# A change to a kernel

A Trainium2 kernel in Tile for eight cores. Each change is traced through the code before it is run; then its result is given, and at the end why.

## The inputs

From the reference program:

~~~python
D_MODEL = 1024
BATCH = 1
SEQ = 1024
DEPTH = 1
MIX_WIDTH = D_MODEL
RET_HEADS = 4
RET_DK = MIX_WIDTH // (2 * RET_HEADS)
RET_DV = MIX_WIDTH // (2 * RET_HEADS)
RET_WIDTH = RET_HEADS * RET_DV
RET_CHUNK = 128
DIFF_HEADS = 4
DIFF_DQK = MIX_WIDTH // (4 * DIFF_HEADS)
DIFF_DV = 2 * DIFF_DQK
DIFF_WIDTH = DIFF_HEADS * DIFF_DV
Q_BLOCK = 128
IN_SPLITS = [RET_HEADS * RET_DK, RET_HEADS * RET_DK, RET_WIDTH, RET_WIDTH,
             DIFF_HEADS * 2 * DIFF_DQK, DIFF_HEADS * 2 * DIFF_DQK, DIFF_WIDTH]
IN_COLS = sum(IN_SPLITS)
IN_OFFSETS = [int(o) for o in np.cumsum(IN_SPLITS)[:-1]]
PEER_HEADS = 8
PEER_TOPK = 16
N_KEYS = 128
N_EXPERTS = N_KEYS * N_KEYS
PEER_DQ = 256
PEER_TOKEN_BLOCK = 128
RMS_EPS = 1e-6
NEG_INF = -1e30
kernel_name = "hybrid_retnet_diffattn_peer"
_drawn_inputs = setup_float32
def setup_float32(seed: int = 0) -> dict:
    key = jax.random.key(0)
    ks = jax.random.split(key, 13)
    f = jnp.float32
    x = jax.random.normal(ks[0], (BATCH, SEQ, D_MODEL), f)
    norm_mix_g = 1.0 + 0.02 * jax.random.normal(ks[1], (DEPTH, D_MODEL), f)
    w_in = jax.random.normal(ks[2], (DEPTH, D_MODEL, IN_COLS), f) * D_MODEL ** -0.5
    diff_lambda = 0.1 * jax.random.normal(ks[3], (DEPTH, 4, DIFF_DQK), f)
    diff_subln_g = 1.0 + 0.02 * jax.random.normal(ks[4], (DEPTH, DIFF_DV), f)
    w_out = jax.random.normal(ks[5], (DEPTH, MIX_WIDTH, D_MODEL), f) * MIX_WIDTH ** -0.5
    norm_ffn_g = 1.0 + 0.02 * jax.random.normal(ks[6], (DEPTH, D_MODEL), f)
    peer_wq = jax.random.normal(ks[7], (DEPTH, D_MODEL, PEER_HEADS * PEER_DQ), f) * D_MODEL ** -0.5
    peer_subkeys = jax.random.normal(ks[8], (DEPTH, PEER_HEADS, 2, N_KEYS, PEER_DQ // 2), f) * (PEER_DQ // 2) ** -0.5
    peer_u = jax.random.normal(ks[9], (DEPTH, N_EXPERTS, D_MODEL), f) * D_MODEL ** -0.5
    peer_v = jax.random.normal(ks[10], (DEPTH, N_EXPERTS, D_MODEL), f) * PEER_TOPK ** -0.5
    final_norm_g = 1.0 + 0.02 * jax.random.normal(ks[11], (D_MODEL,), f)
    return {"x": x, "norm_mix_g": norm_mix_g, "w_in": w_in, "diff_lambda": diff_lambda,
            "diff_subln_g": diff_subln_g, "w_out": w_out, "norm_ffn_g": norm_ffn_g,
            "peer_wq": peer_wq, "peer_subkeys": peer_subkeys, "peer_u": peer_u,
            "peer_v": peer_v, "final_norm_g": final_norm_g}
def setup_float32(seed=0):
    import zlib
    import numpy as np
    out = dict(_drawn_inputs(seed))
    spreads = {}
    factors = {'diff_lambda': 7.069, 'diff_subln_g': 4.006, 'norm_ffn_g': 9.808, 'final_norm_g': 8.041}
    for name, (base, spread) in spreads.items():
        noise = np.random.default_rng([zlib.crc32(name.encode()), seed]).standard_normal(out[name].shape)
        drawn = base * np.exp(spread * noise) if base else spread * noise
        out[name] = __import__('jax').numpy.asarray(drawn.astype(out[name].dtype))
    for name, factor in factors.items():
        out[name] = (out[name] * factor).astype(out[name].dtype)
    return out
def setup_inputs():
    return {k: jnp.asarray(v).astype(jnp.bfloat16) for k, v in setup_float32(0).items()}
~~~

## The kernel

This version passes the check below. Parts that the changes do not touch are left out, as marked.

~~~python
from contextlib import ExitStack
import numpy as np
import ml_dtypes
import concourse.bass as bass
import concourse.tile as tile
from concourse import mybir
from concourse.replica_groups import get_hbm_peer
F32 = mybir.dt.float32
F16 = mybir.dt.float16
BF = mybir.dt.bfloat16
U16 = mybir.dt.uint16
OP = mybir.AluOpType
AF = mybir.ActivationFunctionType
AX = mybir.AxisListType
GROUPS = [list(range(8))]
SEG = [16 // (a + 1) for a in range(16)]
START = np.cumsum([0] + SEG)[:16]
NCAND = sum(SEG)
BIGNEG = -3.0e38
def input_shard_spec():
    return {}
def _tables():
    r = np.arange(128)
    m = np.arange(128)
    dmask = np.zeros((8, 128, 2, 4, 128), np.float64)
    causal = np.zeros((8, 128, 2, 128), np.float32)
    causT = np.zeros((8, 128, 2, 128), np.float32)
    kpos = np.zeros((8, 2, 9, 512), np.float64)
    qrow = np.zeros((9, 4, 2, 64), np.float64)
    qrow[0] = 1.0
    for b in range(4):
        qrow[1 + 2 * b, b, 0] = 60000.0
        qrow[2 + 2 * b, b, 1] = 60000.0
    for c in range(8):
        h, p = c // 2, c % 2
        lg = np.log1p(-(2.0 ** (-5.0 - h)))
        slope = 2.0 ** (-8.0 * (h + 1) / 4)
        koff = [128 * (r // 64) + 64 * (p if u == 0 else 1 - p) + r % 64 for u in range(2)]
        qoff = 128 * (m // 64) + 64 * p + m % 64
        for u in range(2):
            for d in range(4):
                dist = 256 * d + qoff[None, :] - koff[u][:, None]
                dmask[c, :, u, 3 - d, :] = np.where(dist >= 0, np.exp(lg * np.maximum(dist, 0)), 0.0) * 128.0 ** -0.5
            causal[c, :, u, :] = np.where(qoff[:, None] >= koff[u][None, :], 0.0, -1e30)
            causT[c, :, u, :] = causal[c, :, u, :].T
            kpos[c, u, 0] = slope * (256 * np.arange(4)[:, None] + koff[u][None, :]).reshape(-1)
        krow = kpos[c, 1].reshape(9, 4, 2, 64)
        for b in range(4):
            krow[1 + 2 * b, b, 1] = -60000.0
            if p == 0:
                krow[1 + 2 * b, b, 0] = -60000.0
                krow[2 + 2 * b, b, 1] = -60000.0
    startx = np.broadcast_to(START[1:, None], (15, 16))
    dstartx = np.broadcast_to(np.diff(START)[:, None], (15, 16))
    iota16 = np.broadcast_to(np.arange(16)[:, None], (16, 16))
    dec = np.concatenate([startx.reshape(-1), dstartx.reshape(-1), iota16.reshape(-1)])
    return dict(
        dmask=dmask.astype(np.float16),
        causal=np.stack([causal[:, :, 0], causT[:, :, 0]], 2).astype(ml_dtypes.bfloat16),
        rows=np.stack([kpos[:, 0], kpos[:, 1], np.broadcast_to(qrow.reshape(1, 9, 512), (8, 9, 512))], 2).astype(np.float16),
        blk8=(m[:, None] // 8 == m[None, :] // 8).astype(ml_dtypes.bfloat16),
        blk4=(m[:64, None] // 4 == m[None, :64] // 4).astype(np.float32),
        rep4=(np.arange(4)[:, None] == m[None, :64] % 4).astype(ml_dtypes.bfloat16),
        rep8=(np.arange(8)[:, None] == m[None, :] % 8).astype(ml_dtypes.bfloat16),
        ones=np.ones((128, 128), np.float16),
        idf=np.eye(128).astype(np.float16),
        idb=np.eye(128).astype(ml_dtypes.bfloat16),
        iotax=np.broadcast_to(np.arange(128)[None, :, None], (128, 128, 16)).astype(np.float16),
        dec=np.broadcast_to(dec[None], (128, dec.size)).astype(np.float16),
    )
def kernel(tc, ins, outs):
    nc = tc.nc
    tab = {k: nc.inline_tensor(np.ascontiguousarray(v), name="tab_" + k) for k, v in _tables().items()}
    x, w_in, w_out, wq = ins["x"], ins["w_in"], ins["w_out"], ins["peer_wq"]
    out = outs[0]
    ET = mybir.EngineType
    spid = nc.sync.snap(nc.sync.partition_id())
    spar = nc.sync.snap(spid % 2)
    shead = nc.sync.snap(spid // 2)
    V, S, G, T = nc.vector, nc.scalar, nc.gpsimd, nc.tensor
    K = 1024
    def xchg(dst, src, stream, rearrange=None, repeat=None):
        with tc.collective(replica_groups=GROUPS, shared_outs=[dst], sems=1, stream=stream) as cc:
            (recv,) = cc.sems
            inc = cc.remote_dma_broadcast_einops(dst, src, remote_sem=recv, rearrange=rearrange, repeat=repeat)
            cc.wait_inc(recv, inc, acquire=[dst])
    with ExitStack() as es:
        cst = es.enter_context(tc.sbuf_pool(name="cst", bufs=1))
# ... lines 89 to 92 left out
        def bt(shape, dt, off, name):
            return big.tile(shape, dt, offset=int(off), name=name)
        def pa(shape, dt, name):
            return pools[0].tile(shape, dt, name=name, tag="a")
        def pb(shape, dt, name):
            return pools[1].tile(shape, dt, name=name, tag="b")
        idf = cst.tile([128, 128], F16, name="idf")
        idb = cst.tile([128, 128], BF, name="idb")
        gmix = cst.tile([128, 8], BF, name="gmix")
        gffn = cst.tile([128, 8], BF, name="gffn")
        xt = [bt([128, 2, 1024], BF, (96 + 4 * q) * K, f"x{q}") for q in range(2)]
        xv = x[0].rearrange("(i e two r) d -> e two r i d", e=2, two=2, r=64)
        def load_x(hf):
            for e in range(2):
                nc.sync.dma_start(
                    out=xt[hf][64 * e:64 * e + 64, :, :],
                    in_=xv[e, bass.ds(spar, 1), :, 2 * hf:2 * hf + 2, :].rearrange("o r i d -> (o r) i d"))
        win = {s: bt([128, 8, 128], BF, (112 + 2 * z) * K, f"win{s}") for z, s in enumerate((1, 5, 0, 4))}
        wvg = bt([128, 8, 3, 128], BF, 120 * K, "wvg")
# ... lines 112 to 115 left out
        def load_w(s):
            return nc.sync.dma_start(out=wdst[s], in_=wv[s, :, :, bass.ds(shead, 1), :].rearrange("p k o c -> p k (o c)"))
        nc.scalar.dma_start(out=idb[:], in_=tab["idb"][:, :])
        nc.scalar.dma_start(out=gmix[:], in_=ins["norm_mix_g"][0].rearrange("(k p) -> p k", p=128), allow_slow_non_contiguous=True)
        wrm = cst.tile([128, 1], F32, name="wrm")
        G.memset(wrm[:], 0.0)
        epsT = cst.tile([128, 2], F32, name="epsT")
        G.memset(epsT[:, 0:1], 1e-6)
        G.memset(epsT[:, 1:2], 4e-6)
        def table(func, src=None):
            S.activation(out=wrm[:], in_=wrm[:] if src is None else src, func=func, scale=0.0, bias=epsT[:, 0:1])
        def rstd(dst, src, scale, bias):
            S.activation(out=dst, in_=src, func=AF.Sqrt, scale=scale, bias=bias)
            V.reciprocal(out=dst, in_=dst)
        table(AF.Sqrt)
        ones = cst.tile([128, 128], F16, name="ones")
        load_x(0)
        load_x(1)
        load_w(5)
        nc.sync.dma_start(out=idf[:], in_=tab["idf"][:, :])
        load_w(4)
        nc.sync.dma_start(out=ones[:], in_=tab["ones"][:, :])
        load_w(1)
        load_w(0)
        kq = bt([128, 2, 3, 512], F16, 129 * K, "kq")
        kA, kB = ([kq[:, z, u, :] for u in range(2)] for z in range(2))
        qA, qB = kq[:, 0, 2, :], kq[:, 1, 2, :]
        G.memset(kq[64:128, 0, :, :], 0.0)
        G.memset(kq[0:64, 1, :, :], 0.0)
        G.memset(kq[96:97, 0, 0:2, :], 1.0)
        G.memset(kq[32:33, 1, 0:2, :], 1.0)
        vv = [bt([128, 4, 2, 130], F16, 138 * K + 2304 * u, f"vv{u}") for u in range(2)]
        G.memset(vv[0][:, :, :, 128:130], 1.0)
        nmw = [[bt([128, 128], F16, 183 * K + 1024 + 256 * (4 * z + i), f"nmw{z}{i}") for i in range(4)] for z in range(2)]
        for z in range(2):
            for i in range(4):
                G.memset(nmw[z][i][:], 0.0)
        rsrc = tab["rows"][bass.ds(spid, 1), :, :, :].rearrange("o p u j -> (o p) u j")
        nc.sync.dma_start(out=kq[64:73, 0, :, :], in_=rsrc)
        nc.sync.dma_start(out=kq[0:9, 1, :, :], in_=rsrc)
        causal = bt([128, 2, 128], BF, 128 * K, "causal")
        nc.sync.dma_start(out=causal[:], in_=tab["causal"][bass.ds(spid, 1), :, :, :].rearrange("o p z j -> (o p) z j"))
        for z in (2, 6):
            load_w(z)
        dmask = bt([128, 2, 4, 128], F16, 126 * K, "dmask")
        dl = cst.tile([128, 4, 64], BF, name="dl")
        gsub = cst.tile([128, 1], BF, name="gsub")
        def load_misc():
            first = nc.sync.dma_start(out=dl[:], in_=ins["diff_lambda"][0:1, :, :].to_broadcast([128, 4, 64]))
            nc.sync.dma_start(out=gsub[:], in_=ins["diff_subln_g"][0].rearrange("(p o) -> p o", o=1), allow_slow_non_contiguous=True)
            nc.sync.dma_start(out=gffn[:], in_=ins["norm_ffn_g"][0].rearrange("(k p) -> p k", p=128), allow_slow_non_contiguous=True)
            nc.sync.dma_start(out=dmask[:], in_=tab["dmask"][bass.ds(spid, 1), :, :, :, :].rearrange("o p u d m -> (o p) u d m"))
            return first
        gmf = cst.tile([128, 8], F32, name="gmf")
        V.tensor_copy(out=gmf[:], in_=gmix[:])
        ss4 = cst.tile([128, 4], F32, name="ss4")
        rs4 = cst.tile([128, 4], F32, name="rs4")
        rs4h = cst.tile([128, 4], F32, name="rs4h")
        xT = bt([128, 8, 512], F16, 145 * K, "xT")
        rB = bt([128, 512], F32, 165 * K, "rB")
        wz = bt([128, 512], BF, 155 * K, "wz")
        V.memset(wz[:], 0.0)
        def warm(n, l=None, r=None, pool=None):
            ps = (pool or pa)([128, 512], F32, "warm")
            for _ in range(n):
                T.matmul(ps[:], l if l is not None else wz[:, 0:128], r if r is not None else wz[:], start=True, stop=True)
        def rewarm(n, pool=None):
            warm(n, ones[:], dmask[:, 0, :, :].rearrange("p d m -> p (d m)"), pool)
        def xpose(hf):
            for z in range(2):
                ps = (pb if hf == 0 else pa)([128, 4, 2, 128], BF, f"pt{hf}{z}")
                for k in range(4):
                    for j in range(2):
                        kt = 4 * z + k
                        T.transpose(ps[:, k, j, :], xt[hf][:, j, kt * 128:(kt + 1) * 128], idb[:])
                cols = slice(hf * 256, (hf + 1) * 256)
                if z == 0 or hf == 0:
                    V.tensor_tensor(out=xT[:, 4 * z:4 * z + 4, cols], in0=ps[:].rearrange("p k j m -> p k (j m)"), in1=gmf[:, 4 * z:4 * z + 4].unsqueeze(2).to_broadcast([128, 4, 256]), op=OP.mult)
                else:
                    for k in range(4):
                        S.activation(out=xT[:, 4 + k, cols], in_=ps[:, k, :, :].rearrange("p j m -> p (j m)"), func=AF.Copy, scale=gmf[:, 4 + k:5 + k])
        def norm_sq(js):
            for j in js:
                src = xt[j // 2][:, j % 2, :]
                junk = bt([128, 1024], BF, (167 + 2 * (j % 2)) * K, f"junk{j}")
                if j != 2:
                    S.activation(out=junk[:], in_=src, func=AF.Square, accum_out=ss4[:, j:j + 1])
                else:
                    V.scalar_tensor_tensor(out=junk[:], in0=src, scalar=1.0, in1=src, op0=OP.mult, op1=OP.mult, accum_out=ss4[:, j:j + 1])
        def norms():
            rstd(rs4[:], ss4[:], 1.0 / 1024, epsT[:, 0:1])
            table(AF.Exp, ss4[:, 0:1])
            V.tensor_scalar(out=rs4h[:], in0=rs4[:], scalar1=0.5, scalar2=None, op0=OP.mult)
        def norm_rows():
            pr = pa([128, 4, 128], F32, "prB")
            for j in range(4):
                dg = sm.tile([128, 128], F16, name="dg", bufs=4)
                V.tensor_scalar(out=dg[:], in0=idf[:], scalar1=rs4[:, j:j + 1], scalar2=None, op0=OP.mult)
                T.matmul(pr[:, j, :], ones[:], dg[:], start=True, stop=True)
            S.activation(out=rB[:], in_=pr[:].rearrange("p j m -> p (j m)"), func=AF.Copy)
        kr = [bt([128, 512], F16, (135 + u) * K, f"kr{u}") for u in range(2)]
        qr = bt([128, 512], F16, 137 * K, "qr")
        sil = bt([128, 4, 128], F32, 143 * K, "sil")
        def proj_mm(s, kts, ps=None):
            if ps is None:
                ps = pa([128, 512], F32, "pp")
            for kt in kts:
                T.matmul(ps[:], win[s][:, kt, :], xT[:, kt, :], start=kt == 0, stop=kt == 7)
            return ps
        def proj_half(s, ps, hf):
            for kt in range(8):
                c = slice(hf * 256, hf * 256 + 256)
                T.matmul(ps[:, c], win[s][:, kt, :], xT[:, kt, c], start=kt == 0, stop=kt == 7)
        def proj_ev(s, ps):
            if s == 1:
                return V.tensor_tensor(out=kr[0][:], in0=ps[:], in1=rB[:], op=OP.mult)
            elif s == 0:
                V.tensor_tensor(out=qr[:], in0=ps[:], in1=rB[:], op=OP.mult)
            elif s == 5:
                V.tensor_tensor(out=kA[0][0:64, :], in0=ps[0:64, :], in1=rB[0:64, :], op=OP.mult)
                return V.tensor_tensor(out=kB[0][64:128, :], in0=ps[64:128, :], in1=rB[64:128, :], op=OP.mult)
            else:
                V.scalar_tensor_tensor(out=qA[0:64, :], in0=ps[0:64, :], scalar=0.125, in1=rB[0:64, :], op0=OP.mult, op1=OP.mult)
                V.scalar_tensor_tensor(out=qB[64:128, :], in0=ps[64:128, :], scalar=0.125, in1=rB[64:128, :], op0=OP.mult, op1=OP.mult)
        def proj_vg(b):
            ps = pb([128, 384], F32, "pp")
            for kt in range(8):
                T.matmul(ps[:], xT[:, kt, b * 128:(b + 1) * 128], wvg[:, kt, :, :].rearrange("p s c -> p (s c)"), start=kt == 0, stop=kt == 7)
            vlast = S.activation(out=vv[0][:, b, :, 0:128], in_=ps[:, 0:256].rearrange("p (s c) -> p s c", s=2), func=AF.Copy, scale=rs4[:, b:b + 1])
            th = sm.tile([128, 128], F32, name="th", bufs=2)
            rg = sm.tile([128, 128], F32, name="rg", bufs=2)
            S.activation(out=th[:], in_=ps[:, 256:384], func=AF.Tanh, scale=rs4h[:, b:b + 1])
            S.activation(out=rg[:], in_=ps[:, 256:384], func=AF.Copy, scale=rs4[:, b:b + 1])
            def late():
                V.scalar_tensor_tensor(out=sil[:, b, :], in0=th[:], scalar=1.0, in1=rg[:], op0=OP.add, op1=OP.mult)
            return vlast, late
        ysend = bt([128, 8, 2, 64], F16, 161 * K, "ysend")
        yrecv = bt([128, 2, 8, 64], F16, 163 * K, "yrecv")
        nlam = cst.tile([128, 1], F32, name="nlam")
        gsf = cst.tile([128, 1], F32, name="gsf")
        PT, smk = {}, {}
        halves = ((qA, kA, 96), (qB, kB, 32))
        def blk(i):
            return slice(i * 128, (i + 1) * 128)
        psS = {}
        def att_s(i, z):
            n = i + 1
            q_, k_, row = halves[z]
            ps = psS[i, z] = pa([128, 2, 512], F32, "psS")
            for u in range(2):
                T.matmul(ps[:, u, 0:n * 128], q_[:, blk(i)], k_[u][:, 0:n * 128], start=True, stop=u == 1)
                if u == 0:
                    T.matmul(ps[:, u, blk(i)], idb[:], causal[:, 0, :], start=False, stop=True)
            with nc.allow_low_precision("row max rounded to fp16"):
                V.tensor_reduce(out=nmw[z][i][:, row:row + 1], in_=ps[:, :, 0:n * 128], axis=AX.XY, op=OP.max, negate=True)
        def att_p(i, z):
            q_, k_, row = halves[z]
            pn = psS[i, z][:, 0, 0:128]
            T.matmul(pn, nmw[z][i][:], idf[:], start=True, stop=True)
            S.activation(out=q_[row:row + 1, blk(i)], in_=psS[i, z][row:row + 1, 0, 0:128], func=AF.Copy)
        def att_t(i, z):
            n = i + 1
            q_, k_, row = halves[z]
            ps = pa([128, 2, 4, 128], F32, "psT")
            for u in range(2):
                for kb in range(n):
                    T.matmul(ps[:, u, kb, :], k_[u][:, blk(kb)], q_[:, blk(i)], start=True, stop=kb != i or u == 1)
                    if kb == i and u == 0:
                        T.matmul(ps[:, u, kb, :], idb[:], causal[:, 1, :], start=False, stop=True)
            PT[i, z] = bt([128, 2, 4, 128], F16, (96 + 4 * i + 2 * z) * K, f"PT{i}{z}")
            S.activation(out=PT[i, z][:, :, 0:n, :], in_=ps[:, :, 0:n, :], func=AF.Exp)
        def att_r(i, us=(0, 1)):
            n = i + 1
            if us[0] == 0:
                smk[i] = bt([128, 2, 4, 128], F16, (145, 147, 167, 169)[i] * K, f"smk{i}")
            for u in us:
                ps = pb([128, 4, 128], F32, "pr")
                for kb in range(n):
                    T.matmul(ps[:, kb, :], kr[u][:, blk(kb)], qr[:, blk(i)], start=True, stop=True)
                V.tensor_tensor(out=smk[i][:, u, 0:n, :], in0=ps[:, 0:n, :], in1=dmask[:, u, 3 - i:4, :], op=OP.mult)
        class PoView:
            def __init__(self, r, d):
                self.r, self.d = r, d
            def __getitem__(self, k):
                p, z, c = k
                if isinstance(z, slice):
                    return self.d[p, z.start - 1:z.stop - 1, c]
                return self.d[p, z - 1, c] if z else self.r[p, c]
        pos = {}
        def att_av(i):
            late = i < 2
            if late:
                po = PoView(pb([128, 130], F32, "por"), pa([128, 2, 130], F32, "pod"))
            else:
                po = pb([128, 3, 130], F32, "po")
            kbs = [(u, kb) for u in range(2) for kb in range(i + 1)]
            for z in range(3):
                w = 129
                for t, (u, kb) in enumerate(kbs):
                    lhs = smk[i] if z == 0 else PT[i, z - 1]
                    T.matmul(po[:, z, 0:w], lhs[:, u, kb, :], vv[u][:, kb, min(z, 1), 0:w], start=t == 0, stop=t == len(kbs) - 1)
            if late:
                pos[i] = po
# ... lines 319 to 325 left out
        yy = [sm.tile([128, 2, 2, 128], F16, name="yy", bufs=2) for _ in range(2)]
        ssr = cst.tile([128, 4], F32, name="ssr")
        ssd = cst.tile([128, 4], F32, name="ssd")
        def jk():
            return sm.tile([128, 128], F16, name="jk", bufs=3)[:]
        def zrec(i):
            rz = sm.tile([128, 2], F32, name="rz", bufs=4)
            V.reciprocal(out=rz[:].unsqueeze(2), in_=pos[i][:, 1:3, 128:129])
            return rz
        def zlam(rz):
            V.tensor_tensor(out=rz[:, 1:2], in0=rz[:, 1:2], in1=nlam[:], op=OP.mult)
        def ret_sq(i):
            S.activation(out=jk(), in_=pos[i][:, 0, 0:128], func=AF.Square, accum_out=ssr[:, i:i + 1])
        def norm_a3():
            ret_sq(3)
            rz = zrec(3)
            zlam(rz)
            dy = pos[3][:, 1, 0:128]
            S.activation(out=dy, in_=dy, func=AF.Copy, scale=rz[:, 0:1])
            V.scalar_tensor_tensor(out=dy, in0=pos[3][:, 2, 0:128], scalar=rz[:, 1:2], in1=dy, op0=OP.mult, op1=OP.add)
        def norm_a2():
            rz = zrec(2)
            zlam(rz)
            dy, d2 = pos[2][:, 1, 0:128], pos[2][:, 2, 0:128]
            G.tensor_scalar(out=dy, in0=dy, scalar1=rz[:, 0:1], scalar2=None, op0=OP.mult)
            G.tensor_scalar(out=d2, in0=d2, scalar1=rz[:, 1:2], scalar2=None, op0=OP.mult)
            G.tensor_tensor(out=dy, in0=dy, in1=d2, op=OP.add)
        def root(t, sc, b):
            S.activation(out=t[:], in_=t[:], func=AF.Sqrt, scale=sc, bias=epsT[:, b:b + 1])
# ... lines 355 to 384 left out
        def att_yT():
            pt = {(0, 0): pa([128, 2, 2, 128], F16, "pt0")}
            pt[0, 1] = pt[0, 0]
            for k in (1, 0):
# ... lines 389 to 392 left out
            def dst(g, k):
                return ysend[:, 4 * g:4 * g + 4, k, :].rearrange("p (j s) m -> p j s m", j=2)
            def src(g, k):
                return (pt[0, 0][:, k] if g == 0 else pt[g, k][:]).rearrange("p j (s m) -> p j s m", s=2)
# ... lines 397 to 400 left out
        uT = [bt([128, 8, 128], BF, 2 * K * (e + 4), f"uT{e}") for e in range(16)]
        uview = ins["peer_u"][0]
        un = {}
        def load_u(e1):
            un[e1] = bt([128, 1024], BF, (155, 157, 159, 171, 173, 175, 177, 179, 181, 120, 122, 165, 167, 169, 171, 173)[e1] * K, f"un{e1}")
            return nc.sync.dma_start(out=un[e1][:], in_=uview[bass.ds(spid * 2048 + e1 * 128, 128), :])
        def upose(e1, eng=None, late=False, pool=None):
            pt = (pool or pb)([128, 8, 128], BF, "pu")
            for kt in range(8):
                T.transpose(pt[:, kt, :], un[e1][:, kt * 128:(kt + 1) * 128], idb[:])
            eng = eng or ("a" if e1 % 2 else "v")
            def evac():
                if eng == "a":
                    S.activation(out=uT[e1][:], in_=pt[:], func=AF.Copy)
                else:
                    V.tensor_copy(out=uT[e1][:], in_=pt[:])
            if late:
                return evac
            evac()
        with tc.manual_schedule(engines={ET.PE, ET.Activation, ET.DVE}):
            warm(9)
            norm_sq((0, 1))
            xpose(0)
            xpose(1)
            norm_sq((2, 3))
            p5 = pa([128, 512], F32, "pp")
            proj_half(5, p5, 0)
            norms()
        gfp = cst.tile([128, 128], BF, name="gfp")
        g8 = cst.tile([8, 128], BF, name="g8")
        rep8 = cst.tile([8, 128], BF, name="rep8")
        blk8 = cst.tile([128, 128], BF, name="blk8")
        blk4 = cst.tile([64, 64], F32, name="blk4")
        rep4 = cst.tile([4, 64], BF, name="rep4")
        g4 = cst.tile([4, 256], BF, name="g4")
        gfp4 = cst.tile([64, 256], BF, name="gfp4")
        gff = cst.tile([128, 8], F32, name="gff")
        ups = iter(range(16))
        def up(k=1, eng=None, pool=None):
            for _ in range(k):
                upose(next(ups), eng, pool=pool)
        def after(inst, dep):
            tc.add_manual_dep(inst.ins, dep.ins.name, mybir.DependencyInfo(mybir.DependencyClass.Sync, mybir.DependencyReason.DATA), reason="bulk loads follow the key/value exchange")
        remote = [(kA[1][0:64, :], kA[0][0:64, :]), (kB[1][64:128, :], kB[0][64:128, :]), (kr[1][:], kr[0][:]), (vv[1][:], vv[0][:])]
        with tc.manual_schedule(engines={ET.PE, ET.SP, ET.Activation, ET.DVE}):
            wo = bt([128, 8, 1024], BF, 72 * K, "wo")
            wov = w_out[0].rearrange("(k p) d -> p k d", p=128)
            skn = bt([128, 16, 128], BF, 88 * K, "skn")
            skT = bt([128, 16, 128], BF, 92 * K, "skT")
            wqs = bt([128, 8, 2048], BF, 40 * K, "wqs")
            def load_q(kt):
                return nc.sync.dma_start(out=wqs[:, kt, :], in_=wq[0, kt * 128:(kt + 1) * 128, :])
            def load_wo(q):
                return nc.sync.dma_start(out=wo[:, 2 * q:2 * q + 2, :], in_=wov[:, 2 * q:2 * q + 2, :])
            xown = bt([128, 1024], BF, 153 * K, "xown")
            proj_half(5, p5, 1)
            p4 = proj_mm(4, range(5))
            norm_rows()
            kb = proj_ev(5, p5)
            after(load_w(3), kb)
            proj_mm(4, range(5, 8), p4)
            p1 = proj_mm(1, range(8))
            proj_ev(4, p4)
            proj_ev(1, p1)
            U = [(3, 0), (3, 1), (2, 0), (2, 1), (1, 0), (1, 1), (0, 0), (0, 1)]
            with tc.collective(replica_groups=GROUPS, shared_outs=[d for d, _ in remote], sems=4, stream="kv") as cc:
                for arm in tc.SwitchCoreId([ET.Pool], n=128):
                    peer = get_hbm_peer(arm.pa)
                    for (d, s_), sem in zip(remote[:3], cc.sems):
                        cc.remote_dma(d, s_, remote_sem=sem, pid=peer.peer_pid, routing_id=peer.peer_routing_id, dma_engine_mask=peer.peer_dma_mask)
                for (d, s_), sem in zip(remote[:3], cc.sems):
                    cc.wait_inc(sem, 16, acquire=[d])
                load_misc()
                for e1 in range(9):
                    load_u(e1)
                load_wo(0)
                p0 = proj_mm(0, range(4), pb([128, 512], F32, "pp"))
                att_s(*U[0])
                att_s(*U[1])
                proj_ev(0, proj_mm(0, range(4, 8), p0))
                lp = bt([128, 2, 64], F32, 183 * K, "lp")
                lsum = sm.tile([128, 2], F32, name="lsum")
                lex = sm.tile([128, 2], F32, name="lex")
                dl4 = dl[:].rearrange("p (a b) d -> p a b d", b=2)
                for n in range(4):
                    att_p(*U[n])
                    vdone, silu = proj_vg(n)
                    if n == 3:
                        att_p(*U[4])
                    att_t(*U[n])
                    if n in (1, 2):
                        att_r(4 - n, (0,))
                    if n < 3:
                        silu()
                    if n == 0:
                        V.tensor_tensor(out=lp[:], in0=dl4[:, :, 0, :], in1=dl4[:, :, 1, :], op=OP.mult)
                        V.tensor_reduce(out=lsum[:], in_=lp[:], axis=AX.X, op=OP.add)
                    if n == 1:
                        S.activation(out=lex[:], in_=lsum[:], func=AF.Exp)
                    if n < 3:
                        att_s(*U[n + 2])
                    if n in (1, 2):
                        att_r(4 - n, (1,))
                    if n == 2:
                        V.scalar_tensor_tensor(out=nlam[:], in0=lex[:, 1:2], scalar=-0.2, in1=lex[:, 0:1], op0=OP.add, op1=OP.subtract)
                        V.tensor_scalar(out=gsf[:], in0=gsub[:], scalar1=0.8, scalar2=None, op0=OP.mult)
                        V.tensor_copy(out=gff[:], in_=gffn[:])
                for arm in tc.SwitchCoreId([ET.Pool], n=128):
                    peer = get_hbm_peer(arm.pa)
                    cc.remote_dma(vv[1][:], vv[0][:], remote_sem=cc.sems[3], pid=peer.peer_pid, routing_id=peer.peer_routing_id, dma_engine_mask=peer.peer_dma_mask)
                cc.wait_inc(cc.sems[3], 16, acquire=[vv[1][:]])
            load_wo(1)
            load_wo(2)
            after(load_wo(3), vdone)
            nc.sync.dma_start(out=xown[:], in_=x[0, bass.ds(spid * 128, 128), :])
            nc.sync.dma_start(out=skn[:], in_=ins["peer_subkeys"][0].rearrange("h s k d -> (h s k) d").rearrange("(p j) d -> p j d", j=16))
            nc.sync.dma_start(out=g8[:], in_=ins["final_norm_g"][:].rearrange("(k c) -> k c", k=8))
            nc.sync.dma_start(out=rep8[:], in_=tab["rep8"][:, :])
            nc.sync.dma_start(out=blk8[:], in_=tab["blk8"][:, :])
            nc.sync.dma_start(out=blk4[:], in_=tab["blk4"][:, :])
            nc.sync.dma_start(out=rep4[:], in_=tab["rep4"][:, :])
            nc.sync.dma_start(out=g4[:], in_=ins["final_norm_g"][:].rearrange("(k c) -> k c", k=4))
            for kt in range(4):
                load_q(kt)
            att_s(*U[5])
            att_r(1)
            att_t(*U[4])
            att_p(*U[5])
            att_s(*U[6])
            silu()
            att_r(0)
            att_t(*U[5])
            att_s(*U[7])
            att_p(*U[6])
            att_av(3)
            att_t(*U[6])
            att_p(*U[7])
            norm_a3()
            att_av(2)
            att_t(*U[7])
            table(AF.Sqrt, PT[0, 1][:, 0, 0, 0:1])
            norm_a2()
            att_av(1)
            att_av(0)
            norm_0()
            two = [pa([128, 2, 8, 128], BF, f"pu{z}") for z in range(2)]
            ids = [next(ups) for _ in range(4)]
            for z in range(2):
                for j in range(2):
                    for kt in range(8):
                        T.transpose(two[z][:, j, kt, :], un[ids[2 * z + j]][:, kt * 128:(kt + 1) * 128], idb[:])
            ydone = att_yT()
            ev = [upose(next(ups), e, late=True) for e in ("a", "v")]
            for j in range(2):
                V.tensor_copy(out=uT[ids[j]][:], in_=two[0][:, j])
# ... lines 556 to 560 left out
            pools[1] = es.enter_context(tc.psum_pool(name="psB", bufs=4))
            after(load_q(4), ydone)
            load_q(5)
            load_q(6)
# ... lines 565 to 569 left out
        def load_v(e1):
            return nc.sync.dma_start(out=vt[e1][:], in_=ins["peer_v"][0][bass.ds(spid * 2048 + e1 * 128, 128), :])
        def skpose(q):
            pt = pb([128, 8, 128], BF, "pu")
            for kt in range(8):
                T.transpose(pt[:, kt, :], skn[:, q * 8 + kt, :], idb[:])
            dst = skT[:].rearrange("d a b -> d (a b)").rearrange("d (m j) -> d m j", j=16)[:, :, q * 8:q * 8 + 8]
            src = pt[:].rearrange("p j m -> p m j")
            if q:
                S.activation(out=dst, in_=src, func=AF.Copy)
            return lambda: V.tensor_copy(out=dst, in_=src)
        with tc.manual_schedule(engines={ET.PE, ET.Activation, ET.DVE}):
            x2h = bt([128, 1024], F16, 150 * K, "x2h")
            sx = sm.tile([128, 3], F32, name="sx", bufs=1)
            n_sq = 0
            for c0, w in ((0, 512), (512, 256), (768, 256)):
                px = pa([128, w], F32, "px")
                for kind in range(2):
                    for h in range(4):
                        kb = kind * 4 + h
                        T.matmul(px[:], yrecv[:, kind, 2 * h:2 * h + 2, :].rearrange("p r m -> p (r m)"), wo[:, kb, c0:c0 + w], start=kb == 0, stop=kb == 7)
                c = slice(c0, c0 + w)
                V.tensor_tensor(out=x2h[:, c], in0=px[:], in1=xown[:, c], op=OP.add)
                jx = bt([128, w], F16, 144 * K + c0 * 2, f"jx{c0}")
                S.activation(out=jx[:], in_=x2h[:, c], func=AF.Square, accum_out=sx[:, n_sq:n_sq + 1])
                n_sq += 1
            rx = sm.tile([128, 1], F32, name="rx", bufs=1)
            V.tensor_scalar(out=sx[:, 0:1], in0=sx[:, 0:1], scalar1=1.0 / 1024, scalar2=1e-6, op0=OP.mult, op1=OP.add)
            V.scalar_tensor_tensor(out=sx[:, 0:1], in0=sx[:, 1:2], scalar=1.0 / 1024, in1=sx[:, 0:1], op0=OP.mult, op1=OP.add)
            rstd(rx[:], sx[:, 2:3], 1.0 / 1024, sx[:, 0:1])
            dgx = sm.tile([128, 128], F16, name="dg", bufs=4)
            V.tensor_scalar(out=dgx[:], in0=idf[:], scalar1=rx[:], scalar2=None, op0=OP.mult)
            xnT = cst.tile([128, 8, 128], F16, name="xnT")
            skpose(1)
            ev = [upose(next(ups), e, late=True) for e in ("v", "a")]
            ev.append(skpose(0))
            pxn = [pa([128, 4, 128], F32, "pxn") for _ in range(2)]
            for kt in (4, 5, 6, 7, 0, 1, 2, 3):
                T.matmul(pxn[kt // 4][:, kt % 4, :], x2h[:, kt * 128:(kt + 1) * 128], dgx[:], start=True, stop=True)
            pxt = pa([128, 8, 128], F16, "pxt")
            for kt in range(8):
                T.transpose(pxt[:, kt, :], x2h[:, kt * 128:(kt + 1) * 128], idf[:])
            pgf = pa([128, 512], F32, "pgf")
            T.matmul(pgf[:, 0:128], rep8[:], g8[:], start=True, stop=True)
            T.matmul(pgf[0:64, 128:384], rep4[:], g4[:], start=True, stop=True)
            V.tensor_tensor(out=xnT[:, 0:4, :], in0=pxn[0][:], in1=gff[:, 0:4].unsqueeze(2).to_broadcast([128, 4, 128]), op=OP.mult)
            for kt in range(4, 8):
                xdone = S.activation(out=xnT[:, kt, :], in_=pxn[1][:, kt - 4, :], func=AF.Copy, scale=gff[:, kt:kt + 1])
            for f in ev:
                f()
            xall = bt([128, 8, 8, 128], F16, 96 * K, "xall")
            xchg(xall[:], xnT[:], "x", repeat="R p k t -> S p R k t")
            for e1 in range(12, 16):
                after(load_u(e1), xdone)
            for e1 in range(4):
                after(load_v(e1), xdone)
        with tc.manual_schedule(engines={ET.PE}):
            qT = bt([128, 16, 128], F16, 160 * K, "qT")
            Sc = bt([128, 16, 128], F32, 152 * K, "Sc")
            def q_mm(g):
                ps = pb([128, 4, 128], F32, "pq")
                for j in range(4):
                    hs = g * 4 + j
                    for kt in range(8):
                        T.matmul(ps[:, j, :], wqs[:, kt, hs * 128:(hs + 1) * 128], xnT[:, kt, :], start=kt == 0, stop=kt == 7)
                V.tensor_copy(out=qT[:, g * 4:g * 4 + 4, :], in_=ps[:])
            def s_mm(g):
                ps2 = pb([128, 4, 128], F32, "pq")
                for j in range(4):
                    hs = g * 4 + j
                    T.matmul(ps2[:, j, :], qT[:, hs, :], skT[:, hs, :], start=True, stop=True)
                S.activation(out=Sc[:, g * 4:g * 4 + 4, :], in_=ps2[:], func=AF.Copy)
            q_mm(0)
            x2T = bt([128, 8, 128], F16, 176 * K, "x2T")
            S.activation(out=x2T[:], in_=pxt[:], func=AF.Copy)
            V.tensor_copy(out=gfp[:], in_=pgf[:, 0:128])
            V.tensor_copy(out=gfp4[:], in_=pgf[0:64, 128:384])
            for g in range(1, 4):
                q_mm(g)
                s_mm(g - 1)
                up(3 if g < 3 else 2)
            dec = bt([128, 736], F16, 183 * K - 384, "dec")
            after(nc.sync.dma_start(out=dec[:], in_=tab["dec"][:, :]), xdone)
            iotax = bt([128, 128, 16], F16, 183 * K + 1536 - 384, "iotax")
            after(nc.sync.dma_start(out=iotax[:], in_=tab["iotax"][:, :, :]), xdone)
            vals = bt([128, 16, 16], F32, 180 * K, "vals")
            idxs = cst.tile([128, 16, 16], U16, name="idxs")
            cand = bt([128, 8, NCAND], F32, 181 * K, "cand")
            ctop = cst.tile([128, 8, 16], F32, name="ctop")
            cpos = cst.tile([128, 8, 16], U16, name="cpos")
            W3 = cst.tile([128, 3, 8, 16], F16, name="W3")
            WT = cst.tile([128, 3, 128], F16, name="WT")
            def topk():
                for hs in range(16):
                    S2 = sm.tile([128, 128], F32, name="S2", bufs=2)
                    V.max(out=vals[:, hs, 0:8], in_=Sc[:, hs, :])
                    V.match_replace(out=S2[:], in_to_replace=vals[:, hs, 0:8], in_values=Sc[:, hs, :], imm_value=BIGNEG)
                    V.max(out=vals[:, hs, 8:16], in_=S2[:])
                    V.max_index(out=idxs[:, hs, 0:8], in_max=vals[:, hs, 0:8], in_values=Sc[:, hs, :])
                    V.max_index(out=idxs[:, hs, 8:16], in_max=vals[:, hs, 8:16], in_values=S2[:])
                idf16 = sm.tile([128, 16, 16], F16, name="idf16", bufs=1)
                V.tensor_copy(out=idf16[:], in_=idxs[:])
                vh = vals[:].rearrange("p (h s) k -> p h s k", s=2)
                ih = idf16[:].rearrange("p (h s) k -> p h s k", s=2)
                for (a0, a1) in ((0, 1), (1, 2), (2, 3), (3, 4), (4, 5), (5, 8), (8, 16)):
                    n, na = SEG[a0], a1 - a0
                    o = int(START[a0])
                    V.tensor_tensor(
# ... lines 678 to 681 left out
                for h in range(8):
                    c2 = sm.tile([128, NCAND], F32, name="c2", bufs=2)
# ... lines 684 to 688 left out
                ce = sm.tile([128, 8, 16], F32, name="ce", bufs=1)
                V.tensor_tensor(out=ce[:], in0=ctop[:], in1=ctop[:, :, 0:1].to_broadcast([128, 8, 16]), op=OP.subtract)
                S.activation(out=ce[:], in_=ce[:], func=AF.Exp)
                csum = sm.tile([128, 8], F32, name="csum", bufs=1)
                V.tensor_reduce(out=csum[:], in_=ce[:], axis=AX.X, op=OP.add)
                crec = sm.tile([128, 8], F32, name="crec", bufs=1)
                V.reciprocal(out=crec[:], in_=csum[:])
                V.tensor_tensor(out=W3[:, 0, :, :], in0=ce[:], in1=crec[:].unsqueeze(2).to_broadcast([128, 8, 16]), op=OP.mult)
                pf = sm.tile([128, 8, 16], F16, name="pf", bufs=1)
                V.tensor_copy(out=pf[:], in_=cpos[:])
                d1 = sm.tile([128, 8, 15], F16, name="d1", bufs=1)
# ... lines 700 to 705 left out
                bsum = sm.tile([128, 8, 16], F16, name="bsum", bufs=1)
                isum = sm.tile([128, 8, 16], F16, name="isum", bufs=1)
                def b4(ap, n):
                    return ap.unsqueeze(1).to_broadcast([128, 8, n, 16])
# ... lines 710 to 720 left out
            def wpose():
                ptw = pb([128, 3, 128], F16, "ptw")
                for q in range(3):
                    T.transpose(ptw[:, q, :], W3[:, q, :, :].rearrange("p h k -> p (h k)"), idf[:])
                V.tensor_copy(out=WT[:], in_=ptw[:])
            act = bt([128, 8, 16, 128], F16, 112 * K, "act")
            def u_mm(e1):
                for hf in range(2):
                    ps = pa([128, 512], F32, "pact")
                    for kt in range(8):
                        T.matmul(ps[:], uT[e1][:, kt, :], xall[:, :, kt, hf * 64:(hf + 1) * 64], start=kt == 0, stop=kt == 7)
                    S.activation(
                        out=act[:, 4 * hf:4 * hf + 4, e1, :].rearrange("p i (r t) -> p i r t", t=16),
                        in_=ps[:].rearrange("p (r i t) -> p i r t", r=8, i=4), func=AF.Gelu)
                if e1 + 4 < 16:
                    load_v(e1 + 4)
# ... lines 737 to 744 left out
            def g_prep(i):
                tsl = slice(16 * i, 16 * i + 16)
                def bc(q):
                    return WT[:, q, tsl].unsqueeze(1).to_broadcast([128, 128, 16])
                A, B = oh[0][i % 2], oh[1][i % 2]
                V.tensor_tensor(out=A[:], in0=iotax[:], in1=bc(1), op=OP.is_equal)
                V.tensor_tensor(out=A[:], in0=A[:], in1=bc(0), op=OP.mult)
                V.tensor_tensor(out=B[:], in0=iotax[:], in1=bc(2), op=OP.is_equal)
                gs[i] = bt([128, 8, 16, 16], F16, (88, 92, 88, 92, 32, 36, 88, 92)[i] * K, f"gs{i}")
            def g_tq(i, tq):
                A, B = oh[0][i % 2], oh[1][i % 2]
                gsv = gs[i][:].rearrange("p s e t -> p (s e) t")
                pg = pb([128, 4, 128], F32, "pg")
                for tt in range(4):
                    T.matmul(pg[:, tt, :], B[:, :, tq * 4 + tt], A[:, :, tq * 4 + tt], start=True, stop=True)
                S.activation(out=gsv[:, :, tq * 4:tq * 4 + 4], in_=pg[:].rearrange("p t e -> p e t"), func=AF.Copy)
            def g_send(i):
                cc = cc_[0]
                inc = cc.remote_dma_broadcast_einops(gdst[i][:], gs[i][:], remote_sem=cc.sems[i], rearrange="R p S e t -> S p R e t")
                cc.wait_inc(cc.sems[i], inc, acquire=[gdst[i][:]])
            def g_mul(i):
                for eh in range(2):
                    av = act[:, i, eh * 8:eh * 8 + 8, :].rearrange("p e (r t) -> p e r t", t=16)
                    V.tensor_tensor(out=av, in0=av, in1=gdst[i][:, :, eh * 8:eh * 8 + 8, :].rearrange("p r e t -> p e r t"), op=OP.mult)
            def v_mm(i):
                os_ = bt([128, 8, 16, 8], F16, (96 + 2 * (i % 2)) * K, f"os{i}")
                def evac(po, d0, n, eng):
                    src = po[:, 0:n, :].rearrange("p k (s t) -> p k s t", t=16)
                    dst = os_[:, :, :, d0:d0 + n].rearrange("p s t k -> p k s t")
                    if eng:
                        V.tensor_copy(out=dst, in_=src)
                    else:
                        S.activation(out=dst, in_=src, func=AF.Copy)
                last = i == 7
                for db in range(8):
                    single = last and db >= 6
                    if db % 2 == 0 or single:
                        po = pa([128, 2, 128], F32, "pv")
                    pd = 0 if single else db % 2
                    for e1 in range(16):
# ... lines 785 to 787 left out
                    elif db % 2:
                        evac(po, db - 1, 2, db % 4 == 3)
                    if db % 2 and i + 6 < 8:
                        g_tq(i + 6, db // 2)
                    if db == 2 and i + 1 < 8:
                        g_mul(i + 1)
                    if db == 2 and i:
                        r_add(i - 1)
                    if db == 4 and i + 7 < 8:
                        g_prep(i + 7)
                    if db == 0 and i >= 2:
                        r_out(i - 2)
                        r_send(i - 2)
                    if db == (5 if last else 6) and i:
                        r_sq(i - 1)
                    if last and db == 6:
                        r_out(6)
                cc = cc_[0]
# ... lines 806 to 823 left out
            def r_res():
                ps = pb([64, 2, 128], F32, "pfs")
                xr = bt([128, 16, 8], F16, 105 * K, "xr7")
                V.tensor_copy(out=xr[:], in_=x2T[:, :, 112:128].rearrange("p k t -> p t k"))
                for q in range(2):
                    T.matmul(ps[:, q, :], xr[:].rearrange("p t k -> p (t k)").rearrange("p (m w) -> p w m", w=2)[:, q, :], idf[:], start=q == 0, stop=False)
                return ps
            def r_sum(ps):
                a1 = bt([128, 4, 128], F16, 104 * K, "a1_7")
                rv = orecv[7][:].rearrange("p r t k -> p r (t k)")
                V.tensor_tensor(out=a1[:], in0=rv[:, 0:4, :], in1=rv[:, 4:8, :], op=OP.add)
                for q in range(2):
                    for r in range(4):
                        T.matmul(ps[:, q, :], a1[:, r, :].rearrange("p (m w) -> p w m", w=2)[:, q, :], idf[:], start=False, stop=q == 1 and r == 3)
            def r_sq(i, pft=None):
                o = (100 + 4 * (i % 3)) * K
# ... lines 840 to 844 left out
                sf = sm.tile([n, 1], F32, name=f"sf{w}", bufs=2)
# ... lines 846 to 848 left out
                if i < 7:
                    hl = sm.tile([n, 2], BF, name="hl", bufs=2)
# ... lines 851 to 854 left out
            def r_out(i):
# ... lines 856 to 860 left out
                if i == 7:
                    T.matmul(pss[:], blk4[:], sf[:], start=True, stop=True)
                else:
                    for z in range(2):
                        T.matmul(pss[:], blk8[:], sf[:, z:z + 1], start=z == 0, stop=z == 1)
                rf = sm.tile([n, 1], F32, name=f"rf{w}", bufs=2)
                rstd(rf[:], pss[:], 1.0 / 1024, epsT[0:n, 0:1])
                fo = bt([n, 128 * w], BF, o + 3072, f"fo{i}")
                V.scalar_tensor_tensor(out=fo[:], in0=src, scalar=rf[:], in1=(gfp4 if i == 7 else gfp)[:], op0=OP.mult, op1=OP.mult)
                fin[i] = fo
            def r_send(i):
                fo = fin[i]
                cc = cc_[0]
                inc = cc.remote_dma_broadcast_einops(frecv[i][:], fo[:], remote_sem=cc.sems[16 + i], repeat="R p c -> S p R c")
                cc.wait_inc(cc.sems[16 + i], inc, acquire=[frecv[i][:]])
                nc.sync.dma_start(out=oview4[i] if i == 7 else oview[i], in_=frecv[i][:])
            u_mm(0)
            s_mm(3)
# ... lines 879 to 907 left out
~~~

## The check

Each version is built for the chip and then run in the instruction-level simulator with its race detector on. The run must end, and the outputs must be finite and agree with the reference within bounds. A version can fail by a data race, a semaphore race, a deadlock, NaN or inf, wrong values, a read of memory that it has not written, or a refusal by the build. The simulator fills memory that was never written with NaN and refuses most reads of bytes that still belong to an earlier tile. Tile gives a tile its slot at its first write; tiles of one tag take their slots in the order in which the code first writes them, while other ready work may be reordered; a deadlock over slots is found when the kernel is built. The race detector takes semaphore waits and drains, with what follows from them, as order. Queue order serves between TensorE's matmuls and transposes, except in the row-tile case below; on another engine it does not order a compute instruction's write after an earlier compute instruction's read, whatever the distance. It also counts as data races, when nothing orders them, two engines on one PSUM bank and 32-partition quadrant, reads included; two matmuls from different row tiles of one tiling mode into one bank and quadrant; and two Pool instructions in which different Q7 cores both read or both write the same 16 partitions, the cores being counted from each operand's start partition. A wait on an engine's compute instruction covers its earlier compute instructions. Most reads of SBUF or PSUM bytes last written under another tensor's name are refused, padding included.

## Change 1, to the kernel above

~~~diff
--- before.py
+++ after.py
@@ -24,7 +24,6 @@
     m = np.arange(128)
     dmask = np.zeros((8, 128, 2, 4, 128), np.float64)
     causal = np.zeros((8, 128, 2, 128), np.float32)
-    causT = np.zeros((8, 128, 2, 128), np.float32)
     kpos = np.zeros((8, 2, 9, 512), np.float64)
     qrow = np.zeros((9, 4, 2, 64), np.float64)
     qrow[0] = 1.0
@@ -42,7 +41,6 @@
                 dist = 256 * d + qoff[None, :] - koff[u][:, None]
                 dmask[c, :, u, 3 - d, :] = np.where(dist >= 0, np.exp(lg * np.maximum(dist, 0)), 0.0) * 128.0 ** -0.5
             causal[c, :, u, :] = np.where(qoff[:, None] >= koff[u][None, :], 0.0, -1e30)
-            causT[c, :, u, :] = causal[c, :, u, :].T
             kpos[c, u, 0] = slope * (256 * np.arange(4)[:, None] + koff[u][None, :]).reshape(-1)
         krow = kpos[c, 1].reshape(9, 4, 2, 64)
         for b in range(4):
@@ -56,7 +54,7 @@
     dec = np.concatenate([startx.reshape(-1), dstartx.reshape(-1), iota16.reshape(-1)])
     return dict(
         dmask=dmask.astype(np.float16),
-        causal=np.stack([causal[:, :, 0], causT[:, :, 0]], 2).astype(ml_dtypes.bfloat16),
+        causal=causal[:, :, 0].astype(ml_dtypes.bfloat16),
         rows=np.stack([kpos[:, 0], kpos[:, 1], np.broadcast_to(qrow.reshape(1, 9, 512), (8, 9, 512))], 2).astype(np.float16),
         blk8=(m[:, None] // 8 == m[None, :] // 8).astype(ml_dtypes.bfloat16),
         blk4=(m[:64, None] // 4 == m[None, :64] // 4).astype(np.float32),
@@ -153,8 +151,8 @@
         rsrc = tab["rows"][bass.ds(spid, 1), :, :, :].rearrange("o p u j -> (o p) u j")
         nc.sync.dma_start(out=kq[64:73, 0, :, :], in_=rsrc)
         nc.sync.dma_start(out=kq[0:9, 1, :, :], in_=rsrc)
-        causal = bt([128, 2, 128], BF, 128 * K, "causal")
-        nc.sync.dma_start(out=causal[:], in_=tab["causal"][bass.ds(spid, 1), :, :, :].rearrange("o p z j -> (o p) z j"))
+        causal = bt([128, 128], BF, 128 * K, "causal")
+        nc.sync.dma_start(out=causal[:], in_=tab["causal"][bass.ds(spid, 1), :, :].rearrange("o p j -> (o p) j"))
         for z in (2, 6):
             load_w(z)
         dmask = bt([128, 2, 4, 128], F16, 126 * K, "dmask")
@@ -265,7 +263,7 @@
             for u in range(2):
                 T.matmul(ps[:, u, 0:n * 128], q_[:, blk(i)], k_[u][:, 0:n * 128], start=True, stop=u == 1)
                 if u == 0:
-                    T.matmul(ps[:, u, blk(i)], idb[:], causal[:, 0, :], start=False, stop=True)
+                    T.matmul(ps[:, u, blk(i)], idb[:], causal[:], start=False, stop=True)
             with nc.allow_low_precision("row max rounded to fp16"):
                 V.tensor_reduce(out=nmw[z][i][:, row:row + 1], in_=ps[:, :, 0:n * 128], axis=AX.XY, op=OP.max, negate=True)
         def att_p(i, z):
@@ -273,17 +271,20 @@
             pn = psS[i, z][:, 0, 0:128]
             T.matmul(pn, nmw[z][i][:], idf[:], start=True, stop=True)
             S.activation(out=q_[row:row + 1, blk(i)], in_=psS[i, z][row:row + 1, 0, 0:128], func=AF.Copy)
-        def att_t(i, z):
+        def att_t(i, z, defer=False):
             n = i + 1
             q_, k_, row = halves[z]
             ps = pa([128, 2, 4, 128], F32, "psT")
             for u in range(2):
                 for kb in range(n):
-                    T.matmul(ps[:, u, kb, :], k_[u][:, blk(kb)], q_[:, blk(i)], start=True, stop=kb != i or u == 1)
-                    if kb == i and u == 0:
-                        T.matmul(ps[:, u, kb, :], idb[:], causal[:, 1, :], start=False, stop=True)
+                    T.matmul(ps[:, u, kb, :], k_[u][:, blk(kb)], q_[:, blk(i)], start=True, stop=True)
             PT[i, z] = bt([128, 2, 4, 128], F16, (96 + 4 * i + 2 * z) * K, f"PT{i}{z}")
             S.activation(out=PT[i, z][:, :, 0:n, :], in_=ps[:, :, 0:n, :], func=AF.Exp)
+            if not defer:
+                att_c(i, z)
+        def att_c(i, z):
+            d = PT[i, z][:, 0, i, :]
+            G.affine_select(out=d, in_=d, pattern=[[1, 128]], compare_op=OP.is_ge, fill=0.0, base=0, channel_multiplier=-1)
         def att_r(i, us=(0, 1)):
             n = i + 1
             if us[0] == 0:
@@ -487,7 +488,7 @@
                     vdone, silu = proj_vg(n)
                     if n == 3:
                         att_p(*U[4])
-                    att_t(*U[n])
+                    att_t(*U[n], defer=n == 3)
                     if n in (1, 2):
                         att_r(4 - n, (0,))
                     if n < 3:
@@ -509,6 +510,7 @@
                     peer = get_hbm_peer(arm.pa)
                     cc.remote_dma(vv[1][:], vv[0][:], remote_sem=cc.sems[3], pid=peer.peer_pid, routing_id=peer.peer_routing_id, dma_engine_mask=peer.peer_dma_mask)
                 cc.wait_inc(cc.sems[3], 16, acquire=[vv[1][:]])
+                att_c(*U[3])
             load_wo(1)
             load_wo(2)
             after(load_wo(3), vdone)
~~~

### Trace

1. The diff, hunk by hunk.
   - `_tables` drops `causT`. `causal` becomes the u = 0 slice, with shape (8, 128, 128).
   - The SBUF tile `causal` shrinks from [128, 2, 128] to [128, 128] BF at 128 K, and its DMA view loses the z axis.
   - `att_s` uses `causal[:]` as the moving operand.
   - `att_t` drops the mask matmul on tag "a" PSUM, so every matmul is start and stop.
   - A new `att_c` runs `G.affine_select` in place on `PT[i, z][:, 0, i, :]`.
   - `att_t(*U[n], defer=n == 3)` moves one `att_c` behind the second `wait_inc` in the kv collective.

2. Table and tile shapes.
   - `causal[:, :, 0]` of (8, 128, 2, 128) gives (8, 128, 128), indexed core, query, key.
   - `tab["causal"][bass.ds(spid, 1), :, :]` is [1, 128, 128], and "o p j -> (o p) j" gives [128, 128], which matches the tile.
   - `T.matmul(ps[:, u, blk(i)], idb[:], causal[:], start=False, stop=True)` adds causal[m, r] to out[m, r], the same slice as the old z = 0.
   - The tile occupies 256 bytes from 128 K. `dmask` ends at 128 K (126 K + 2048 bytes) and `kq` starts at 129 K, so neither overlaps it.

3. Does any reader still use the second plane? The only reader of `causal[:, 1, :]` was the removed matmul in `att_t`. No printed reader is left.

4. PSUM accumulation in `att_t`.
   - The tile is [128, 2, 4, 128] F32, one 2 KiB bank per u.
   - For i = 3 there are four matmuls per bank, on disjoint 128-column pieces, each with start=True.
   - The Trainium skill (PSUM page) says `first_mm` clears bits, not data, over the bank.
   - No later matmul accumulates there, so earlier pieces keep their data. The same holds for i = 0 with one piece.

5. Is the select's predicate the right triangle?
   - The affine value is 0 - p + j, and is_ge keeps j >= p.
   - PT has the key on partitions and the query on columns.
   - For u = 0, `koff` is 128*(r//64) + 64*p + r%64 and `qoff` is the same increasing function of m. The condition qoff >= koff is therefore m >= r.
   - At p = 0 every column is kept. At p = 127 only column 127 is kept.
   - The u = 1 diagonal is masked by the -60000 rows in `krow`, for p = 0 and p = 1 alike. Only u = 0 needed the removed matmul.

6. Operand legality for Pool. `PT` comes from `bt`, at 96 K and up in SBUF, so Pool touches no PSUM. It is fp16 [128, 128], unit step, from partition 0. Each Q7 core reads and writes its own 16 partitions, so two `att_c` calls do not cross cores.

7. Ordering of writers and readers.
   - `S.activation` writes PT, `G.affine_select` reads and rewrites it, and `att_av` multiplies with it; part of `att_av` is left out, but the matmul line is printed.
   - Tile tracks the tile's accesses and places waits ACT to Pool and Pool to PE.
   - The deferred one is U[3] = (2, 1). It is written before `att_s(*U[5])`, and its consumer `att_av(2)` comes later.
   - `table(AF.Sqrt, PT[0, 1][:, 0, 0, 0:1])` follows `att_t(*U[7])`, whose `att_c` is not deferred. It reads column 0 after the select: zero on partitions 1 to 127. So its scale=0.0 meets no infinity there.

8. Can Pool block itself?
   - In the loop, n = 0, 1, 2 queue selects for (3, 0), (3, 1), (2, 0). They wait on ACT's exponentials.
   - Those need qA/qB rows, kA/kB and psT slots, with `kA[1]` and `kB[1]` acquired by the first three waits, already before the loop.
   - The second remote send needs `vv[0]`, written by ACT in `proj_vg(3)`. ACT waits on nothing from these selects.
   - The psT slot is freed by the ACT read, not by the select. The select for U[3] comes after the last wait and holds back no send. No cycle is found.

9. What value reaches PT before the select?
   - Previously future keys received -1e30 in PSUM, and Exp gave 0. Now the score is unmasked when `func=AF.Exp` runs and is rounded into an F16 tile.
   - The row maximum comes from `att_s`, where the future keys are still masked. The shift therefore bounds only permitted keys.
   - Core 0 has h = 0 and slope = 2^-2 = 0.25, and `kpos` grows with key position through `qrow[0] = 1.0`.
   - Query m = 0 and key r = 127 have offsets 0 and 191, so the bias difference is 47.75.

10. Is that within fp16?
    - The largest finite fp16 is 65504, and ln 65504 is about 11.09.
    - At core 0 the exponent is about 47.75 plus a content difference of a few units, so Exp gives about 1e20. That is finite in F32 and beyond F16.
    - Even m = 0 against r = 64 (offset 128) gives 32.
    - Slope 0.0625 at h = 1 gives 11.9 at the far corner, near the limit.
    - Cores 0 and 1 exceed it in every diagonal block, i = 0 to 3 and both z.
    - Rounding such a value to fp16 gives an infinity. The Trainium skill does not say that ScalarE saturates on that conversion.

11. Does the infinity reach a result?
    - `affine_select` replaces by a fill value rather than multiplying, so the masked entries become 0.0 and PE sees finite operands.
    - Final outputs would agree with the reference if the infinities may exist in PT between the two instructions.
    - They are nevertheless written by one instruction and read by the next, on cores 0 and 1, on every schedule.

12. Weighing.
    - Shapes, triangle, PSUM groups, ordering and Pool progress all close.
    - The one exposed point is the fp16 overflow in `S.activation(out=PT[i, z][:, :, 0:n, :], ..., func=AF.Exp)`. It is certain from the printed slopes and harmless to the final numbers only if infinities on the way are tolerated.
    - Non-finite values on the way are the leading forecast, with a pass close behind through `fill=0.0`.

Verdict before the run: it produces NaN or inf (chance of passing: 45 in 100).

### Result

The version produced NaN or inf.

~~~text
concourse.bass_interp.WorkerFailure: Worker process crashed during simulation: 1 (exit code 1), 2 (exit code 1), 4 (exit code 1)
Worker 1 raised bass_rust.NonfiniteError: PT30_812 has 4407 nonfinite elements, 26.898193359375%
(The other workers' errors are in this exception's `raised`, and on stderr.)
~~~

## Trying a fix

Steps 9, 10 and 12 found it: 26.898% makes 4407 of 16384 elements, the size of `PT[3, 0][:, 0, 3, :]`, non-finite on worker 1. The message is cut for workers 2 and 4. Repair: cap `ps[:, 0, i, :]` before Exp; Pool cannot reach PSUM.

~~~diff
--- before.py
+++ after.py
@@ -279,4 +279,5 @@
                 for kb in range(n):
                     T.matmul(ps[:, u, kb, :], k_[u][:, blk(kb)], q_[:, blk(i)], start=True, stop=True)
+            V.tensor_scalar(out=ps[:, 0, i, :], in0=ps[:, 0, i, :], scalar1=8.0, scalar2=None, op0=OP.min)
             PT[i, z] = bt([128, 2, 4, 128], F16, (96 + 4 * i + 2 * z) * K, f"PT{i}{z}")
             S.activation(out=PT[i, z][:, :, 0:n, :], in_=ps[:, :, 0:n, :], func=AF.Exp)
~~~

Exp of at most 8 is about 2981, finite in fp16, and `att_c` still zeroes the future keys. Permitted scores stay near or below 0, since the row maximum is already subtracted, so the cap leaves them alone. The new DVE access waits only on earlier matmuls and needs no new tile, so no slot cycle is expected. The remaining risk is a hidden fault in the Pool selects. Chance of passing: 85 in 100.

The patched version passed the check.

The run confirms that finite values ahead of the select are enough; the patched version was not run on a chip. The patch cures the fault and keeps the Pool select and the single-plane `causal`. It gives up direct Exp after the matmuls: each Exp now waits for a VectorE pass over `ps[:, 0, i, :]`. The other place is Exp's output: a wider staging tile, with the masked values narrowed into `PT` afterwards; that was not run. The value 8.0 was tested only as written.

## Why change 1 failed

The message shows the rule: the simulator refuses an instruction that meets an inf in `PT`, even where `fill=0.0` replaces it. The refusal is likely at the read by `affine_select`. Before the change, the mask matmul put -1e30 on future keys, so Exp gave 0.

On a chip, not run, only the checker objects: the select replaces those elements instead of multiplying them, before the AV matmuls read them.

The trace in hindsight. The forecast was right. Steps 9 to 11 decided it.

One false number, step 10: "Exp gives about 1e20"; exp(47.75) is about 5.5e20, which changes nothing. The offsets 128 and 191, the products 32 and 11.9, and the triangle in step 5 recount correctly.

Step 11's open doubt, whether infinities between the two instructions are tolerated, is settled: the simulator refuses them. It also shows that the simulator does not saturate the fp16 conversion. Whether ScalarE does on a chip stays open. The patched version passes with the select in place, which bears out steps 5 to 8 in the simulator. The errors of workers 2 and 4 are not printed.

To carry over. When a causal mask moves from before an exponential to after it, bound the unmasked scores against the row maximum of the permitted keys and the range of the output dtype; this check refuses an instruction that reads an inf there, even if it overwrites the masked entries.
